# A change to a kernel

A Trainium2 kernel in raw Bass. Each change is traced through the code before it is run; then its result is given, and at the end why.

## The inputs

From the reference program:

~~~python
D_MODEL = 1024
BATCH = 1
SEQ = 256
DEPTH = 1
CHUNK = 64
NORM_EPS = 1e-5
SB_HEADS = 8
SB_HEAD_DIM = 64
SB_WIDTH = SB_HEADS * SB_HEAD_DIM
Q_BLOCK = 128
POOL_WINDOWS = (2, 4, 8, 16)
POOL_GROUPS = len(POOL_WINDOWS)
POOL_GROUP_DIM = 128
POOL_WIDTH = POOL_GROUPS * POOL_GROUP_DIM
MIX_WIDTH = SB_WIDTH + POOL_WIDTH
IN_PROJ_WIDTH = 3 * SB_WIDTH + POOL_WIDTH
N_EXPERTS = 32
TOP_K = 4
D_FF = D_MODEL
SWIGLU_LIMIT = 7.0
SWIGLU_ALPHA = 1.702
EXPERT_BLOCK = 256
kernel_name = "stickbreak_pool_hybrid_moe"
_drawn_inputs = setup_inputs
def setup_inputs(seed: int = 0) -> dict:
    key = jax.random.key(seed)
    ks = jax.random.split(key, 17)
    f32 = jnp.float32
    nrm = lambda k, shape, s: jax.random.normal(k, shape, f32) * s
    L = DEPTH
    return {
        "x": jax.random.normal(ks[0], (BATCH, SEQ, D_MODEL), f32),
        "norm1_g": 1.0 + nrm(ks[1], (L, D_MODEL), 0.02),
        "w_in": nrm(ks[2], (L, D_MODEL, IN_PROJ_WIDTH), D_MODEL ** -0.5),
        "sb_norm_g": 1.0 + nrm(ks[3], (L, SB_WIDTH), 0.02),
        "w_pool": nrm(ks[4], (L, POOL_GROUPS, POOL_GROUP_DIM, POOL_GROUP_DIM), POOL_GROUP_DIM ** -0.5),
        "pool_scale": 1.0 + nrm(ks[5], (L, POOL_GROUPS, POOL_GROUP_DIM), 0.02),
        "w_out": nrm(ks[6], (L, MIX_WIDTH, D_MODEL), MIX_WIDTH ** -0.5),
        "norm2_g": 1.0 + nrm(ks[7], (L, D_MODEL), 0.02),
        "w_router": nrm(ks[8], (L, D_MODEL, N_EXPERTS), D_MODEL ** -0.5),
        "b_router": nrm(ks[9], (L, N_EXPERTS), 0.01),
        "w_gate_up": nrm(ks[10], (L, N_EXPERTS, D_MODEL, 2 * D_FF), D_MODEL ** -0.5),
        "b_gate_up": nrm(ks[11], (L, N_EXPERTS, 2 * D_FF), 0.02),
        "w_down": nrm(ks[12], (L, N_EXPERTS, D_FF, D_MODEL), D_FF ** -0.5),
        "b_down": nrm(ks[13], (L, N_EXPERTS, D_MODEL), 0.02),
        "final_norm_g": 1.0 + nrm(ks[14], (D_MODEL,), 0.02),
    }
def setup_inputs(seed=0):
    import zlib
    import numpy as np
    out = dict(_drawn_inputs(seed))
    spreads = {}
    factors = {'b_router': 2.869, 'b_gate_up': 6.653, 'b_down': 7.547, 'final_norm_g': 2.869}
    for name, (base, spread) in spreads.items():
        noise = np.random.default_rng([zlib.crc32(name.encode()), seed]).standard_normal(out[name].shape)
        drawn = base * np.exp(spread * noise) if base else spread * noise
        out[name] = __import__('jax').numpy.asarray(drawn.astype(out[name].dtype))
    for name, factor in factors.items():
        out[name] = (out[name] * factor).astype(out[name].dtype)
    return out
~~~

## The kernel

This version passes the check below. Parts that the changes do not touch are left out, as marked.

~~~python
from contextlib import ExitStack
import concourse.bass as bass
from concourse import mybir
F32 = mybir.dt.float32
I32 = mybir.dt.int32
BF16 = mybir.dt.bfloat16
ALU = mybir.AluOpType
ACT = mybir.ActivationFunctionType
AX_X = mybir.AxisListType.X
P = 128
EPS = 1e-5
TOP_K = 4
# ... lines 13 to 15 left out
SLOTS = 64
SENTINEL = 2.0e38
TAKEN = 3.0e38
def build(nc, x, norm1_g, w_in, sb_norm_g, w_pool, pool_scale, w_out, norm2_g, w_router, b_router,
          w_gate_up, b_gate_up, w_down, b_down, final_norm_g, out):
    _, S, D = x.shape
    NIN = w_in.shape[2]
    _, NE, _, F2 = w_gate_up.shape
    F = F2 // 2
    SBW = sb_norm_g.shape[1]
    _, NG, GC, _ = w_pool.shape
    HD = 64
    TT = S // P
    KD = D // P
    KF = F // P
    NPAIR = SBW // P
    HALF = 512
    assert (S, D, F, NIN, NE, SBW, NG, GC) == (256, 1024, 1024, 2048, 32, 512, 4, 128)
    CHUNK = 2048
    RING = 16
    UP_CHUNKS = KD
    DOWN_CHUNKS = KF // 2
    PER_EXPERT = UP_CHUNKS + DOWN_CHUNKS
    BODY = 4
    PAIRS = 5
    FIRST = 2 + 2 * PAIRS
    NLOOP = (NE - FIRST) // BODY
    PER_PAIR, PER_BODY = 2 * PER_EXPERT, BODY * PER_EXPERT
    EXTRA = 6
    PLACES = RING + EXTRA
# ... lines 46 to 54 left out
    def slot_of(n, stage="ring"):
        if stage == "first":
            return FIRST_PLACES[n]
        if stage == "pair":
            return PAIR_PLACES[n // 2] + n % 2
        return ROUND[n // 2 % len(ROUND)] + n % 2
# ... lines 61 to 72 left out
    def loads_of(n, stage):
        pair = slot_of(n, stage) // 2
# ... lines 75 to 77 left out
            return (first_signals(pair) + pair_signals(pair, n // 2 + 1)
                    + (PAIR_PLACES[SINGLE_LOAD] // 2 == pair))
        return signals(pair) + n // RING + 1
    LAST_LOADS = [(0, c, 24 + c) for c in range(0, 8, 2)]
# ... lines 82 to 87 stand in the diff
        "bgu": b_gate_up.rearrange("l e (r c) -> (l e) r c", c=HALF),
    }
    with ExitStack() as ctx:
        def sb(name, shape, dt=F32):
            return ctx.enter_context(nc.sbuf_tensor(name, shape, dt))
        def sem(name):
            return ctx.enter_context(nc.semaphore(name))
        ring = sb("ring", [P, RING * CHUNK])
# ... lines 96 to 100 left out
        xres = sb("xres", [P, TT, D])
        late = sb("late", [P, 2 * CHUNK])
        xn = late[:, 0:CHUNK].rearrange("p (a b) -> p a b", a=TT)
# ... lines 104 to 106 left out
        fgrow = late[:, CHUNK:CHUNK + D]
        hid31 = late[:, 3072:3584].rearrange("p (a b) -> p a b", a=4)
        scat_one = [late[:, 3584 + S * r:3584 + S * (r + 1)] for r in range(2)]
        area = sb("area", [P, 10240])
        def part(lo, n, a=None):
            v = area[:, lo:lo + n]
            return v if a is None else v.rearrange("p (a b) -> p a b", a=a)
# ... lines 114 to 120 left out
        win = [part(9280 + 272 * i, 272) for i in range(2)]
        sq = part(9824, S)
        h2T = part(0, KD * S, KD)
        xT = part(0, 1024, KD)
        gatec, upc = [part(1024 + HALF * i, HALF) for i in range(2)]
        hid1 = xT[:, 4:8, :]
        diag = [gatec[:, tt * P:(tt + 1) * P] for tt in range(TT)]
        g2rows = part(7744, 2 * P)[0:4, :]
# ... lines 129 to 136 stand in the diff
        small = wpool[:].rearrange("p g c -> p (g c)")
        def table(lo, n):
            return small[:, TT * lo:TT * (lo + n)].rearrange("p (a b) -> p a b", a=TT)
        lg, lgr = table(0, NE + 4), table(36, NE + 4)
# ... lines 141 to 143 left out
        bias = sb("bias", [P, HALF])
# ... lines 145 to 151 left out
        negtri, negones, before, headmean = [masks[:, P * i:P * (i + 1)] for i in range(4)]
# ... lines 153 to 160 left out
        gateT, bdown, fg = xT[:, 0:2, :], wrouter[:].rearrange("p k e -> p (k e)"), vecs[0:8, :]
# ... lines 162 to 165 left out
        gate = sb("gate", [P, TT, NE])
        rank = sb("rank", [P, TT, NE + 2])
        gtab = sb("gtab", [P, TT, NE // 2 + 1, 3])
        stat = sb("stat", [P, 24])
        negtop, epsc, most, info = stat[:, 16:18], stat[:, 18:19], stat[0:1, 19:21], stat[:, 21:24]
        flag = sb("flag", [1, 2], I32)
        acc = ctx.enter_context(nc.psum_tensor("acc", [P, TT, D], F32))
        bank = [acc[:, b // 2, (b % 2) * HALF:(b % 2 + 1) * HALF] for b in range(4)]
# ... lines 174 to 179 left out
        BG, BU, BY, BM = bank[4], bank[5], bank[6], bank[7]
        x_in = [sem(f"x_in{i}") for i in range(TT)]
        vecs_in = [sem(f"vecs_in{i}") for i in range(4)]
        wpool_in, wrouter_in, brow_in, bdown_in, fg_in = map(
            sem, ("wpool_in", "wrouter_in", "brow_in", "bdown_in", "fg_in"))
        wqk_in = [sem(f"wqk_in{i}") for i in range(8)]
        wv_in, wu_in, wout_in = sem("wv_in"), sem("wu_in"), sem("wout_in")
        six_in, once_in, swap_in = map(sem, ("six_in", "once_in", "swap_in"))
        chunk_in = [sem(f"chunk_in{i}") for i in range(PLACES // 2)]
        pickr_ok, diag_ok, lg_s = map(sem, ("pickr_ok", "diag_ok", "lg_s"))
        bias_in = sem("bias_in")
        chunks_used = sem("chunks_used")
        gain_ok = sem("gain_ok")
        row_c, sel_ok = sem("row_c"), sem("sel_ok")
        out_done = sem("out_done")
        consts, ones_c, pool_c, iota_f, edge_c = map(sem, ("consts", "ones_c", "pool_c", "iota_f", "edge_c"))
        vec_t, vec_c, g1_c = sem("vec_t"), sem("vec_c"), sem("g1_c")
        warm = sem("warm")
        ssq, rtd, rinv, spread_ok, roots_ok, roots_c = map(
            sem, ("ssq", "rtd", "rinv", "spread_ok", "roots_ok", "roots_c"))
        tr, tr_c, tr_a, wrouter_c = map(sem, ("tr", "tr_c", "tr_a", "wrouter_c"))
        qk_ok, v_ok, u_ok, wo_half = map(sem, ("qk_ok", "v_ok", "u_ok", "wo_half"))
        q_c, k_c, v_c, v2_c, u_c = map(sem, ("q_c", "k_c", "v_c", "v2_c", "u_c"))
        win_add, win_out, mix_ok = map(sem, ("win_add", "win_out", "mix_ok"))
        z_ok, t1, t2, t3, l_add, l_ok, zc_ok, a_exp, a_ok, o_ok, o_c, sq_ok, ms_ok = map(
            sem, ("z_ok", "t1", "t2", "t3", "l_add", "l_ok", "zc_ok", "a_exp", "a_ok", "o_ok", "o_c",
                  "sq_ok", "ms_ok"))
        hs_rt, hs_inv, sbn = map(sem, ("hs_rt", "hs_inv", "sbn"))
        pool_ok, poolT_ok = sem("pool_ok"), sem("poolT_ok")
        wo_ok, x2_ok = sem("wo_ok"), sem("x2_ok")
        lp_ok, lp_c, g0_ok, x0_ok = map(sem, ("lp_ok", "lp_c", "g0_ok", "x0_ok"))
        lg_ok, lg_c, mx, ntop, t8, mr, mask_ok, ex_ok, exm_ok, den, gate_ok = map(
            sem, ("lg_ok", "lg_c", "mx", "ntop", "t8", "mr", "mask_ok", "ex_ok", "exm_ok", "den",
                  "gate_ok"))
        maskb_ok, rank_ok, rank_c, cnt_m, flag_ok, gtab_ok, gT_ok, gT_c, bd_ok = map(
            sem, ("maskb_ok", "rank_ok", "rank_c", "cnt_m", "flag_ok", "gtab_ok", "gT_ok", "gT_c",
                  "bd_ok"))
        pick_ok, info_ok, info_c, scat_ok, ga_ok, gb_ok, xa_ok, xb_ok = map(
            sem, ("pick_ok", "info_ok", "info_c", "scat_ok", "ga_ok", "gb_ok", "xa_ok", "xb_ok"))
        gc_ok, uc_ok, sig_ok, t_ok, h_ok, hT_ok, hT_c, y_lo, y_hi, comb_ok = map(
# ... lines 220 to 227 stand in the diff
            return wide[:] if gu == 0 else part(1024, 1024)
        def pair_place(slot):
            if slot >= RING + 4:
                return late[:]
            if slot >= RING:
                return part((slot - RING + 1) * CHUNK, 2 * CHUNK)
            return ring[:, slot * CHUNK:(slot + 2) * CHUNK]
        def place(slot):
            return pair_place(slot & ~1)[:, (slot % 2) * CHUNK:(slot % 2 + 1) * CHUNK]
        def up_w(slot, gu, half):
            if slot == ONCE_PLACE:
                return once_half(gu)[:, half * HALF:(half + 1) * HALF]
# ... lines 240 to 247 stand in the diff
            return xn[:, 0, S * j:S * (j + 1)]
        def rows_of(e, c, n):
            if c < UP_CHUNKS:
                src = rows["wgu"][bass.ds(e * D + (c // 2) * 2 * P, 2 * P), :]
                return src.rearrange("(p s) f -> p s f", s=2)[:, c % 2:c % 2 + n, :]
            c -= UP_CHUNKS
            src = rows["wd"][bass.ds(e * F + (c // 2) * 4 * P, 4 * P), :]
            return src.rearrange("(p s) f -> p s f", s=4)[:, 2 * (c % 2):2 * (c % 2) + 2 * n, :]
        block = ctx.enter_context(nc.Block())
        @block.sync
        def _(sp):
            for tt in range(TT):
                sp.dma_start(xres[:, tt, :], x[0, tt * P:(tt + 1) * P, :]).then_inc(x_in[tt], 16)
            for k in range(KD):
                sp.dma_start(w_qk[:, k, :], w_in[0, k * P:(k + 1) * P, 0:2 * SBW]).then_inc(
                    wqk_in[k], 16)
            for w, col, done in ((w_v, 2 * SBW, wv_in), (w_u, 3 * SBW, wu_in)):
                for c in range(2):
                    sp.dma_start(w[:, 4 * c:4 * c + 4, :],
                                 w_in[0, c * HALF:(c + 1) * HALF, col:col + SBW].rearrange(
                                     "(k p) n -> p k n", p=P)).then_inc(done, 16)
# ... lines 269 to 273 left out
            def load_two(e, c, s):
                src = rows_of(e, c, 2)
                dst = pair_place(s).rearrange("p (s f) -> p s f", s=src.shape[1])
                sp.dma_start(dst, src).then_inc(chunk_in[s // 2], 16)
            def load_one(e, c, s, done=None):
                src = rows_of(e, c, 1)
                dst = place(s).rearrange("p (s f) -> p s f", s=src.shape[1])
                sp.dma_start(dst, src).then_inc(chunk_in[s // 2] if done is None else done, 16)
            def load_once(gu):
                sp.dma_start(once_half(gu).unsqueeze(1),
                             rows_of(*FIRST_PAIR[ONCE], 1)[:, :, gu * F:(gu + 1) * F]).then_inc(once_in, 16)
# ... lines 285 to 329 left out
            def pair_loads(e):
                for p in range(LAST + 1):
                    sp.wait_ge(chunks_used, e * PER_EXPERT + (2 * p + 2))
# ... lines 333 to 338 left out
            def ring_loads():
                e = FIRST - 2
                for j, place_of in enumerate(ROUND):
                    p = LAST if j == len(ROUND) - 1 else PAIR_PLACES.index(place_of)
                    if p > SHARED and j == SHARED:
                        sp.wait_ge(chunks_used, e * PER_EXPERT + 2 * SHARED + 2)
                        load_pair(e, LAST)
                    sp.wait_ge(chunks_used, e * PER_EXPERT + 2 * p + 2)
                    load_two(FIRST + j // 6, j % 6 * 2, place_of)
            def load_expert(e, m0, begun=0):
                for c in range(begun, PER_EXPERT, 2):
                    sp.wait_ge(chunks_used, e * PER_EXPERT + (c + 1) - (RING - 1))
# ... lines 351 to 357 left out
            with sp.Fori(0, NLOOP - 2) as i:
                for r in range(BODY):
                    load_expert(i * BODY + (FIRST + BODY + r), r * PER_EXPERT)
            base = NE - BODY
            for r in range(2):
                load_expert(base + r, r * PER_EXPERT)
            base *= PER_EXPERT
            for r, c, m in LAST_LOADS:
                if m is None:
                    load_two(base // PER_EXPERT + 2 + r, c, RING + c - 4)
# ... lines 368 to 385 stand in the diff
            g.memset(ident[:], 0.0).then_inc(pool_c, 1)
            g.memset(negtri[:], -1.0).then_inc(pool_c, 1)
            g.memset(before[:], 1.0).then_inc(pool_c, 1)
            pool.wait_ge(pool_c, 3)
            g.affine_select(ident[:], ident[:], compare_op=ALU.not_equal, fill=1.0, base=0,
                            pattern=[[-1, P]], channel_multiplier=1).then_inc(consts, 1)
            g.affine_select(negtri[:], negtri[:], compare_op=ALU.is_ge, fill=0.0, base=0,
# ... lines 393 to 408 left out
            for gr in range(NG):
                pool.wait_ge(u_c, gr // 2 + 1)
                src = uT[:, gr, :]
                for lev in range(gr + 1):
# ... lines 413 to 417 left out
                    dst = win[lev % 2]
                    g.tensor_tensor(dst[:, 16:16 + S], src[:, 16:16 + S], src[:, 16 - w:16 - w + S],
                                    ALU.add).then_inc(win_add, 1)
                    n += 1
                    src = dst
        @block.scalar
        def _(act):
# ... lines 425 to 433 left out
            for tt in range(TT):
                act.wait_ge(tr, 2 * tt + 2)
                for k in range(4):
                    a.activation(hT[:, 4 + k, tt * P:(tt + 1) * P],
                                 bank[5 + 2 * tt][:, k * P:(k + 1) * P], ACT.Copy,
                                 scale=G1[:, 4 + k:5 + k]).then_inc(tr_a, 1)
            for tt in range(TT):
                a.activation(xn[:, tt, :], xres[:, tt, :], ACT.Square,
                             accum_out=stat[:, tt:tt + 1]).then_inc(ssq, 1)
                act.wait_ge(ssq, tt + 1)
                a.activation(stat[:, 2 + tt:3 + tt], stat[:, tt:tt + 1], ACT.Sqrt, scale=1.0 / D,
                             bias=epsc[:]).then_inc(rtd, 1)
# ... lines 446 to 481 left out
            def head_root(j):
                act.wait_ge(ms_ok, j + 1)
                lo = 0 if j >= 2 else S
                a.activation(head_rms(j), bank[4 + j % 2][:, lo:lo + S], ACT.Sqrt,
                             bias=epsc[:]).then_inc(hs_rt, 1)
# ... lines 487 to 512 left out
            for r in range(4):
                act.dma_start(bias[32 * r:32 * (r + 1), :], rows["bgu"][:, r, :]).then_inc(bias_in, 16)
            act.wait_ge(x2_ok, 2)
            a.activation(xn[:, 0, :], xres[:, 0, :], ACT.Square, accum_out=stat[:, 4:5]).then_inc(ssq, 1)
            act.wait_ge(ssq, 3)
            a.activation(stat[:, 6:7], stat[:, 4:5], ACT.Sqrt, scale=1.0 / D, bias=epsc[:]).then_inc(rtd, 1)
            act.wait_ge(x2_ok, 3)
            a.activation(xn[:, 1, 0:HALF], xres[:, 1, 0:HALF], ACT.Square,
                         accum_out=stat[:, 5:6]).then_inc(ssq, 1)
            act.wait_ge(ssq, 4)
            a.activation(stat[:, 9:10], stat[:, 5:6], ACT.Copy, scale=1.0 / D, bias=EPS).then_inc(ssq, 1)
            act.wait_ge(tr, 7)
            a.activation(h2T[:, 0:4, P:2 * P], bank[6][:].rearrange("p (k t) -> p k t", k=4),
                         ACT.Copy).then_inc(tr_a, 1)
            act.wait_ge(x2_ok, 5)
            a.activation(xn[:, 1, HALF:D], xres[:, 1, HALF:D], ACT.Square,
                         accum_out=stat[:, 8:9]).then_inc(ssq, 1)
            act.wait_ge(ssq, 6)
            a.activation(stat[:, 7:8], stat[:, 8:9], ACT.Sqrt, scale=1.0 / D,
                         bias=stat[:, 9:10]).then_inc(rtd, 1)
            for tt in range(TT):
                act.wait_ge(ntop, tt + 1)
                a.activation(ex[:, tt, :], lg[:, tt, 0:NE], ACT.Exp,
# ... lines 536 to 543 stand in the diff
                for c in range(2):
                    act.wait_ge(gain_ok, c + 1)
                    a.activation(fgrow[:, c * HALF:(c + 1) * HALF], (BY, BU)[c][:], ACT.Copy).then_inc(
                        gain_c, 1)
            def fast_sigmoid(e):
                act.wait_ge(gc_ok, e + 1)
                a.activation(BG[:], gatec, ACT.Sigmoid, scale=ALPHA).then_inc(sig_ok, 1)
            def fast_hidden(e, dst=hidT):
                act.wait_ge(hT_ok, e + 1)
                a.activation(dst, BG[:].rearrange("p (j t) -> p j t", j=4), ACT.Copy).then_inc(hT_c, 1)
            def rows_out(used, r):
                act.wait_ge(chunks_used, used)
                lo = (r % 2) * SLOTS
                a.activation(ypair[lo:lo + SLOTS, 0:HALF], BY[0:SLOTS, :], ACT.Copy).then_inc(y_lo, 1)
            def fast_expert(e, r, gains=False):
                fast_sigmoid(e)
                if gains:
# ... lines 561 to 566 stand in the diff
                        for hf in range(2):
                            n = e * 4 + (2 * tt + hf + 1)
                            act.wait_ge(gc_ok, n)
                            a.activation(BG[:], gatec, ACT.Sigmoid, scale=ALPHA).then_inc(sig_ok, 1)
                            act.wait_ge(hT_ok, n)
                            a.activation(hidT_all[:, 4 * hf:4 * hf + 4, :],
                                         BG[:].rearrange("p (j t) -> p j t", j=4),
                                         ACT.Copy).then_inc(hT_c, 1)
                            act.wait_ge(hT_c, n)
                def swap(n):
                    act.dma_start(place(RING + 4).rearrange("p (s f) -> p s f", s=1 if n == ONCE else 2),
                                  rows_of(*FIRST_PAIR[n], 1)).then_inc(swap_in, 16)
                act.wait_ge(chunk_in[(RING + 4) // 2], 16)
                swap(ONCE)
                many_expert(0)
                act.wait_ge(n_up, 2)
                swap(22)
                with act.Fori(1, NE) as e:
# ... lines 585 to 590 stand in the diff
                act.wait_ge(hT_c, 1)
                fast_sigmoid(1)
                fast_hidden(1, hid1)
                rows_out(2 * UP_CHUNKS + DOWN_CHUNKS, 0)
                rows_out(2 * PER_EXPERT, 1)
# ... lines 596 to 601 left out
                fast_hidden(NE - 2)
                act.wait_ge(hT_c, NE - 1)
                fast_sigmoid(NE - 1)
                fast_hidden(NE - 1, hid31)
# ... lines 606 to 626 stand in the diff
            v = nc.vector
            v.memset(ones[:], 1.0).then_inc(ones_c, 1)
            v.memset(headmean[:], 0.0).then_inc(edge_c, 1)
            dve.wait_ge(edge_c, 1)
# ... lines 631 to 634 left out
            v.memset(epsc[:], EPS).then_inc(edge_c, 1)
# ... lines 636 to 643 left out
            for g in range(NG):
                v.tensor_scalar(edge[:, g, :], edge[:, g, :], float(WINDOWS[g]), None,
                                ALU.mult).then_inc(edge_c, 1)
            v.memset(gtab[:, :, :, 0:2], 0.0).then_inc(edge_c, 1)
            def choose_bias(e):
                return v.tensor_scalar(sel[:].rearrange("p (a b) -> p a b", a=2),
                                       row_of[:].unsqueeze(2).to_broadcast([P, 2, SLOTS]),
                                       iota[:, bass.ds(e, 1)], None, ALU.is_equal).then_inc(sel_ok, 1)
            dve.wait_ge(row_c, 1)
            v.tensor_scalar(row_of[64:P, :], row_of[64:P, :], -64.0, None, ALU.add).then_inc(row_c, 1)
# ... lines 654 to 874 left out
            v.tensor_tensor(exm, ex, mask, ALU.mult).then_inc(exm_ok, 1)
            dve.wait_ge(exm_ok, 1)
            v.reduce_sum(stat[:, 12:14], exm, AX_X).then_inc(den, 1)
            dve.wait_ge(den, 1)
            dve.wait_ge(warm, 1)
            v.reciprocal(stat[:, 14:16], stat[:, 12:14]).then_inc(den, 1)
            dve.wait_ge(den, 2)
            pick_rows(0, pick0)
            for tt in range(TT):
                v.tensor_scalar(gate[:, tt, :], exm[:, tt, :], stat[:, 14 + tt:15 + tt], None,
                                ALU.mult).then_inc(gate_ok, 1)
            dve.wait_ge(gate_ok, 2)
            dve.wait_ge(pool_c, 5)
            for tt in range(TT):
                v.tensor_copy(gtab[:, tt, 0:NE // 2, 0:2],
                              gate[:, tt, :].rearrange("p (q r) -> p q r", r=2)).then_inc(gtab_ok, 1)
# ... lines 891 to 895 left out
            def swiglu(n, ready, gbank, ubank, gc, uc, sg, tm, hh, before_up=None):
# ... lines 897 to 903 left out
                v.scalar_tensor_tensor(out=upc, in0=upc, scalar=1.0, in1=gatec, op0=ALU.add,
                                       op1=ALU.mult).then_inc(tm, 1)
                dve.wait_ge(tm, n)
                dve.wait_ge(sg, n)
                v.tensor_tensor(upc, upc, BG[:], ALU.mult).then_inc(hh, 1)
            def add_x2():
# ... lines 910 to 918 stand in the diff
                v.tensor_copy(ypair[lo:lo + SLOTS, HALF:D], BY[SLOTS:P, :]).then_inc(y_hi, 1)
            def clamped(e, used):
                swiglu(e + 1, (chunks_used, used), BG, BU, gc_ok, uc_ok, sig_ok, t_ok, h_ok)
            def pair_before_last():
# ... lines 923 to 938 left out
                v.tensor_copy(info_one, BM[:, 0:8]).then_inc(info_c, 1)
                dve.wait_ge(info_c, q + 2)
                for r in range(2):
                    d = v.tensor_scalar(scat_one[r], iota[:], info_one[:, 4 * r + 2:4 * r + 3],
                                        info_one[:, 5 * r:5 * r + 1], ALU.is_equal, ALU.mult)
                d.then_inc(scat_ok, 1)
                rows_out(e, 0)
                e += 1
                clamped(e, e * PER_EXPERT + UP_CHUNKS)
                choose_bias(e + 1)
# ... lines 949 to 954 stand in the diff
                choose_bias(NE - 1)
                used += UP_CHUNKS
# ... lines 957 to 964 stand in the diff
                take_info(0)
                scatter_matrix()
                dve.wait_ge(scat_ok, 1)
                take_info(1)
                scale_rows(1)
                dve.wait_ge(chunks_used, UP_CHUNKS + 2)
# ... lines 971 to 979 left out
            def fast_pair(q):
# ... lines 981 to 985 left out
                dve.wait_ge(scat_ok, q + 1)
# ... lines 987 to 994 left out
            with dve.If(crowded):
                dve.wait_ge(once_in, 32)
                gate_rows()
                for tt in range(TT):
                    v.tensor_scalar(diag[tt], ident[:], stat[:, 6 + tt:7 + tt], None,
                                    ALU.mult).then_inc(diag_ok, 1)
                for tt in range(TT):
                    for dst, lo, n in ((many[0], 0, 4), (many[1], 4, 2), (many[2], 6, 2)):
                        kh, k = lo // 4, lo % 4
                        dve.wait_ge(tr, 10 + 2 * tt + kh)
                        v.tensor_tensor(
                            dst[:, :, tt * P:(tt + 1) * P],
                            bank[4 + 2 * tt + kh][:, k * P:(k + n) * P].rearrange("p (k t) -> p k t", k=n),
                            G2[:, lo:lo + n].unsqueeze(2).to_broadcast([P, n, P]),
                            ALU.mult).then_inc(tr_c, 1)
# ... lines 1010 to 1017 stand in the diff
                            swiglu(e * 4 + (2 * tt + hf + 1), (n_up, e * 2 + (tt + 1)), bank[hf],
                                   bank[2 + hf], gc_ok, uc_ok, sig_ok, t_ok, h_ok,
                                   (sig_ok, e * 4 + (2 * tt + hf + 1)))
                        if tt == TT - 1:
                            choose_bias(e + 1)
# ... lines 1023 to 1036 stand in the diff
                gathered_first(4, 2, BY, g0_ok, 3, x0_ok)
                gathered_first(6, 2, bank[0], gb_ok, 1, xb_ok)
                first_pair()
                with dve.Fori(0, NE // 2 - 3) as i:
# ... lines 1041 to 1059 stand in the diff
            def mm(o, l, r, start=False, stop=False):
                return t.matmul(o, l, r, start=start, stop=stop, skip_group_check=True)
            def keep_warm(n):
                for _ in range(n):
                    mm(bank[3][:], ones[:], ones[:].unsqueeze(1).to_broadcast([P, 4, P]), start=True)
# ... lines 1065 to 1297 left out
            def gather_first(lo, n, dst, done, used=0):
                for k in range(lo, lo + n):
                    for tt in range(TT):
# ... lines 1301 to 1303 left out
                        if used and k == lo and tt == 0:
                            m.then_inc(chunks_used, used)
                m.then_inc(done, 1)
# ... lines 1307 to 1310 left out
            def add_b_down():
                pe.wait_ge(bdown_in, 64)
                for n, (tt, r) in enumerate(((0, 0), (0, 2), (1, 1), (1, 3), (1, 0), (1, 2), (0, 1), (0, 3))):
                    rows = slice(32 * r, 32 * (r + 1))
# ... lines 1315 to 1318 left out
            def chunk_wait(i, m, stage):
                slot = slot_of(m, stage)
                if stage == "first" and m == SIXTH:
                    pe.wait_ge(six_in, 16)
                elif stage == "first" and m == ONCE:
                    pe.wait_ge(once_in, 32)
                elif stage == "first":
                    pe.wait_ge(chunk_in[slot // 2], 16 * loads_of(m, stage))
                else:
                    between = 16 * (pair_signals(slot // 2) if stage == "pair" else PER_BODY // RING)
                    pe.wait_ge(chunk_in[slot // 2], i * between + 16 * loads_of(m, stage))
                return slot
            ring_at = {(r, c + n): m if m is None else m + n for r, c, m in LAST_LOADS for n in range(2)}
            def last_slot(r, c):
                m = ring_at[r, c]
                if m is None:
# ... lines 1335 to 1343 stand in the diff
                    pe.wait_ge(pre_ok, 4)
                pe.wait_ge(scat_ok, q + 1)
                pe.wait_ge(y_lo, 2 * q + 2)
                pe.wait_ge(y_hi, 2 * q + 2)
                for tt in range(TT):
                    for hf in range(2):
                        m = mm(bank[2 * tt + hf][:], scat[:, tt * P:(tt + 1) * P],
# ... lines 1351 to 1353 left out
            def up_step(i, n, stage, k, cols, banks=(BG, BU)):
                slot = chunk_wait(i, n, stage)
# ... lines 1356 to 1377 left out
            def first_pair():
# ... lines 1379 to 1407 left out
                for c in range(DOWN_CHUNKS):
                    if c == 2:
                        turn_hidden(1)
                    down_step(c, chunk_wait(0, 2 * UP_CHUNKS + c, "first"))
# ... lines 1412 to 1418 left out
                for c in range(DOWN_CHUNKS):
                    if c == 2:
                        gather(1, 1, xa_ok, gb_ok)
                    down_step(c, chunk_wait(0, 2 * UP_CHUNKS + DOWN_CHUNKS + c, "first"), hid1)
            def down_step(c, slot, src=hidT, dst=BY):
                for s in range(2):
                    f = 2 * c + s
                    half, j = f // 4, f % 4
                    for hf in range(2):
                        m = mm(dst[hf * SLOTS:(hf + 1) * SLOTS, :],
                               src[:, j, half * SLOTS:(half + 1) * SLOTS], down_w(slot, s, hf),
                               start=(f == 0), stop=(f == KF - 1))
                m.then_inc(chunks_used, 1)
            def final_gain():
                pe.wait_ge(fg_in, 16)
                for c in range(2):
                    for r in range(4):
                        m = mm((BY, BU)[c][:, r * P:(r + 1) * P],
                               ident[0:8, 4 * c + r:4 * c + r + 1].to_broadcast([8, P]), fg,
                               start=(r == 0), stop=(r == 3))
                    m.then_inc(gain_ok, 1)
            def info_of_each(q):
                for r in range(2):
                    for tt in range(TT):
# ... lines 1443 to 1458 stand in the diff
                    for k in range(KD):
                        slot = last_slot(r, k)
                        for gu, b in ((0, BG), (1, BU)):
                            for hf in range(2):
                                m = mm(b[hf * SLOTS:(hf + 1) * SLOTS, :],
                                       xT[:, k, r * SLOTS:(r + 1) * SLOTS], up_w(slot, gu, hf),
                                       stop=(k == KD - 1))
                        m.then_inc(chunks_used, 1)
                pe.wait_ge(sel_ok, e + 1)
                pe.wait_ge(gain_c, 2)
# ... lines 1469 to 1475 left out
                add_bias(BU, 64)
                pe.wait_ge(hT_c, e + 1)
                add_bias(BG, 0)
                up(1)
                for c in range(DOWN_CHUNKS):
                    if c == 2:
                        turn_hidden(e + 1)
# ... lines 1483 to 1494 stand in the diff
                cols = slice((r % 2) * SLOTS, (r % 2 + 1) * SLOTS)
                halves = stage == "pair" and r == 0
                pe.wait_ge(sel_ok, e + 1)
                add_bias(BG, 0)
                add_bias(BU, 64)
# ... lines 1500 to 1503 left out
                for k in range(KD):
                    if halves and k == 4:
                        pe.wait_ge(xb_ok, q + 1)
                    up_step(i, m0 + k, stage, k, cols).then_inc(chunks_used, 1)
# ... lines 1508 to 1526 left out
                for c in range(DOWN_CHUNKS):
                    down_step(c, chunk_wait(i, m0 + UP_CHUNKS + c, stage))
# ... lines 1529 to 1540 left out
            with pe.Else():
# ... lines 1542 to 1554 left out
                def all_tokens(i, r, stage, last=False):
                    e = {"first": r, "pair": i * 2 + (2 + r), "ring": i * BODY + (FIRST + r)}[stage]
                    m0 = r * PER_EXPERT
                    def at(c):
                        if stage == "first":
# ... lines 1560 to 1563 left out
                            slot = chunk_wait(i, n, stage)
# ... lines 1565 to 1568 left out
                    used = (0, UP_CHUNKS)[r] if stage == "first" else PER_EXPERT
                    pe.wait_ge(sel_ok, e + 1)
                    for tt in range(TT):
# ... lines 1572 to 1578 left out
                        for k in range(KD):
                            slot = at(k)
# ... lines 1581 to 1595 left out
                        for f in range(KF):
                            slot = at(UP_CHUNKS + f // 2)
# ... lines 1598 to 1634 left out
~~~

## The check

Each version is built for the chip and then run in the instruction-level simulator with its race detector on. The run must end, and the outputs must be finite and agree with the reference within bounds. A version can fail by a data race, a semaphore race, a deadlock, NaN or inf, wrong values, a read of memory that it has not written, or a refusal by the build. The simulator fills memory that was never written with NaN and refuses most reads of bytes that still belong to an earlier tile.

## Change 1, to the kernel above

~~~diff
--- before.py
+++ after.py
@@ -82,6 +82,7 @@
     LAST_LOADS += [(1, c, 32 + c if c < 4 else None) for c in range(0, 8, 2)]
     LAST_LOADS += [(r, 8 + c, 36 + 4 * r + c) for r in range(2) for c in (0, 2)]
     LAST_SINGLE = 40
+    LAST_PARTS = [(0, 2), (2, 1), (3, 1)]
     rows = {
         "wgu": w_gate_up.rearrange("l e d f -> (l e d) f"),
         "wd": w_down.rearrange("l e f d -> (l e f) d"),
@@ -129,8 +130,12 @@
         wide = sb("wide", [P, D])
         ypair = wide[:]
         def ylast(r, half):
-            c = HALF * (r ^ half)
-            return wide[half * SLOTS:(half + 1) * SLOTS, c:c + HALF]
+            return wide[half * SLOTS:(half + 1) * SLOTS, r * HALF:(r + 1) * HALF]
+        def woven(v, lo=0, n=4):
+            return v.rearrange("p (q g c) -> p g q c", g=2, c=P)[:, :, lo:lo + n, :]
+        def banked(v, lo=0, n=4):
+            return v.rearrange("p (g q c) -> p g q c", g=2, c=P)[:, :, lo:lo + n, :]
+        squares = [banked(part(1024 + HALF * tt, HALF), 0, 2) for tt in range(TT)]
         hidT_all = wide[:].rearrange("p (a b) -> p a b", a=KF)
         wpool = sb("wpool", [P, NG, GC])
         hidT = wpool[:]
@@ -220,8 +225,8 @@
             sem, ("gc_ok", "uc_ok", "sig_ok", "t_ok", "h_ok", "hT_ok", "hT_c",
                   "y_lo", "y_hi", "comb_ok"))
         n_up, n_y, n_acc = map(sem, ("n_up", "n_y", "n_acc"))
-        pre_ok, gain_c, y30, y31, *last_in = map(
-            sem, ("pre_ok", "gain_c", "y30", "y31", "last_in0", "last_in1"))
+        pre_ok, gain_c, y30, y31, part_ok, *last_in = map(
+            sem, ("pre_ok", "gain_c", "y30", "y31", "part_ok", "last_in0", "last_in1", "last_in2"))
         sum_ok, fsq, frt, finv, fmul, fin, fin_a = map(
             sem, ("sum_ok", "fsq", "frt", "finv", "fmul", "fin", "fin_a"))
         def once_half(gu):
@@ -240,8 +245,7 @@
             lo = gu * F + half * HALF
             return place(slot)[:, lo:lo + HALF]
         def down_w(slot, s, half):
-            lo = s * D + half * HALF
-            return place(slot)[:, lo:lo + HALF]
+            return woven(place(slot)[:, s * D:(s + 1) * D])[:, half]
         OUT_PARTS = [(0, 0, 0, HALF), (0, 1, HALF, HALF), (1, 2, 0, HALF), (1, 3, HALF, 2 * P),
                      (1, 7, HALF + 2 * P, 2 * P)]
         def head_rms(j):
@@ -368,18 +372,27 @@
                 elif m < LAST_SINGLE:
                     sp.wait_ge(chunks_used, base + m + 2 - RING)
                     load_two(base // PER_EXPERT + 2 + r, c, slot_of(m))
+                elif m > LAST_SINGLE:
+                    sp.wait_ge(chunks_used, base + m + 2 - RING)
+                    for n, (lo, w) in enumerate(LAST_PARTS):
+                        src = rows_of(NE - 1, c, 2)[:, :, 2 * P * lo:2 * P * (lo + w)]
+                        dst = pair_place(slot_of(m)).rearrange("p (s f) -> p s f", s=4)
+                        sp.dma_start(dst[:, :, 2 * P * lo:2 * P * (lo + w)], src).then_inc(
+                            last_in[n] if n else chunk_in[slot_of(m) // 2], 16)
                 else:
                     for n in range(2):
                         sp.wait_ge(chunks_used, base + m + n + 1 - RING)
                         src = rows_of(NE - 1, c + n, 1)
                         dst = place(slot_of(m) + n).rearrange("p (s f) -> p s f", s=src.shape[1])
                         sp.dma_start(dst, src).then_inc(
-                            last_in[(m - LAST_SINGLE) // 2] if n else chunk_in[slot_of(m) // 2], 16)
+                            last_in[0] if n else chunk_in[slot_of(m) // 2], 16)
             sp.wait_ge(fin, 1)
-            sp.dma_start(out[0, 0:P, :], xn[:, 0, :]).then_inc(out_done, 16)
+            sp.dma_start(out[0, 0:P, HALF:D], xn[:, 0, HALF:D]).then_inc(out_done, 16)
+            sp.wait_ge(fin_a, 1)
+            sp.dma_start(out[0, 0:P, 0:HALF], xn[:, 0, 0:HALF]).then_inc(out_done, 16)
             sp.wait_ge(fin, 2)
             sp.dma_start(out[0, P:2 * P, HALF:D], xn[:, 1, HALF:D]).then_inc(out_done, 16)
-            sp.wait_ge(out_done, 48)
+            sp.wait_ge(out_done, 64)
         @block.gpsimd
         def _(pool):
             g = nc.gpsimd
@@ -536,8 +549,8 @@
                              bias=negtop[:, tt:tt + 1]).then_inc(ex_ok, 1)
             act.wait_ge(lg_ok, 2)
             for r in range(4):
-                act.dma_start(bdown[32 * r:32 * (r + 1), :], b_down[0][:, 2 * P * r:2 * P * (r + 1)]).then_inc(
-                    bdown_in, 16)
+                act.dma_start(bdown[32 * r:32 * (r + 1), :].rearrange("p (q c) -> p q c", c=P),
+                              woven(b_down[0], 2 * (r % 2), 2)[:, r // 2]).then_inc(bdown_in, 16)
             act.wait_ge(flag_ok, 2)
             crowded = act.value_load(flag[0:1, 0:1], min_val=0, max_val=1)
             def last_gains():
@@ -561,6 +574,20 @@
                     last_gains()
                 fast_hidden(e)
                 rows_out((e + 1) * PER_EXPERT, r)
+            def final_root():
+                for tt in range(TT):
+                    act.wait_ge(sum_ok, tt + 1)
+                    a.activation(squares[tt], banked(acc[:, tt, :], 0, 2), ACT.Square,
+                                 accum_out=stat[:, 8 + tt:9 + tt]).then_inc(fsq, 1)
+                act.wait_ge(fsq, 2)
+                a.activation(stat[:, 12:14], stat[:, 8:10], ACT.Copy, scale=1.0 / D, bias=EPS).then_inc(fsq, 1)
+                for tt in range(TT):
+                    act.wait_ge(sum_ok, tt + 3)
+                    a.activation(squares[tt], banked(acc[:, tt, :], 2, 2), ACT.Square,
+                                 accum_out=stat[:, 4 + tt:5 + tt]).then_inc(fsq, 1)
+                    act.wait_ge(fsq, tt + 4)
+                    a.activation(stat[:, 10 + tt:11 + tt], stat[:, 4 + tt:5 + tt], ACT.Sqrt, scale=1.0 / D,
+                                 bias=stat[:, 12 + tt:13 + tt]).then_inc(frt, 1)
             with act.If(crowded):
                 def many_expert(e):
                     for tt in range(TT):
@@ -585,6 +612,7 @@
                     many_expert(e)
                 last_gains()
                 a.activation(stat[:, 15:16], epsc[:], ACT.Sqrt).then_inc(warm, 1)
+                final_root()
             with act.Else():
                 fast_sigmoid(0)
                 fast_hidden(0)
@@ -606,21 +634,14 @@
                 a.activation(stat[:, 15:16], epsc[:], ACT.Sqrt).then_inc(warm, 1)
                 act.wait_ge(chunks_used, NE * PER_EXPERT - DOWN_CHUNKS)
                 a.activation(ylast(0, 0), BY[0:SLOTS, :], ACT.Copy).then_inc(y30, 1)
-                act.wait_ge(chunks_used, NE * PER_EXPERT)
-                a.activation(ylast(1, 0), BM[0:SLOTS, :], ACT.Copy).then_inc(y31, 1)
-            for tt in range(TT):
-                act.wait_ge(sum_ok, tt + 1)
-                if tt == 1:
-                    act.wait_ge(fmul, 1)
-                a.activation(xn[:, tt, :], acc[:, tt, :], ACT.Square,
-                             accum_out=stat[:, 8 + tt:9 + tt]).then_inc(fsq, 1)
-                act.wait_ge(fsq, tt + 1)
-                a.activation(stat[:, 10 + tt:11 + tt], stat[:, 8 + tt:9 + tt], ACT.Sqrt,
-                             scale=1.0 / D, bias=epsc[:]).then_inc(frt, 1)
+                act.wait_ge(part_ok, 1)
+                a.activation(wide[:, HALF:HALF + 2 * P], BM[:, 0:2 * P], ACT.Copy).then_inc(y31, 1)
+                final_root()
+            act.wait_ge(finv, 1)
+            a.activation(xn[:, 0, 0:HALF], xn[:, 0, 0:HALF], ACT.Copy, scale=stat[:, 10:11]).then_inc(fin_a, 1)
             act.wait_ge(finv, 2)
-            a.activation(xn[:, 1, 0:HALF], xres[:, 1, 0:HALF], ACT.Copy,
-                         scale=stat[:, 11:12]).then_inc(fin_a, 1)
-            act.wait_ge(fin_a, 1)
+            a.activation(xn[:, 1, 0:HALF], xn[:, 1, 0:HALF], ACT.Copy, scale=stat[:, 11:12]).then_inc(fin_a, 1)
+            act.wait_ge(fin_a, 2)
             act.dma_start(out[0, P:2 * P, 0:HALF], xn[:, 1, 0:HALF]).then_inc(out_done, 16)
         @block.vector
         def _(dve):
@@ -910,9 +931,8 @@
                 dve.wait_ge(bd_ok, 8)
                 for tt in range(TT):
                     for hf in range(2):
-                        b = bank[2 * tt + hf]
-                        v.tensor_tensor(b, b, xres[:, tt, hf * HALF:(hf + 1) * HALF], ALU.add).then_inc(
-                            pre_ok, 1)
+                        b = bank[2 * tt + hf].rearrange("p (q c) -> p q c", c=P)
+                        v.tensor_tensor(b, b, woven(xres[:, tt, :])[:, hf], ALU.add).then_inc(pre_ok, 1)
             def rows_out(e, r, used=None):
                 dve.wait_ge(chunks_used, (e + 1) * PER_EXPERT if used is None else used)
                 lo = (r % 2) * SLOTS
@@ -949,6 +969,11 @@
                 gathered(q + 1, 0, ga_ok, xa_ok)
                 gathered(q + 1, 1, gb_ok, xb_ok)
                 rows_out(e, 1)
+            def gained(tt, lo=0):
+                dve.wait_ge(gain_c, 2)
+                dve.wait_ge(sum_ok, tt + lo + 1)
+                v.tensor_tensor(woven(xn[:, tt, :], lo, 2), banked(acc[:, tt, :], lo, 2), woven(fgrow, lo, 2),
+                                ALU.mult).then_inc(fmul, 1)
             def last_pair():
                 used = (NE - 2) * PER_EXPERT + UP_CHUNKS
                 clamped(NE - 2, used)
@@ -957,8 +982,13 @@
                 clamped(NE - 1, used)
                 dve.wait_ge(chunks_used, used + DOWN_CHUNKS)
                 v.tensor_copy(ylast(0, 1), BY[SLOTS:P, :]).then_inc(y30, 1)
-                dve.wait_ge(chunks_used, used + 2 * DOWN_CHUNKS)
-                v.tensor_copy(ylast(1, 1), BM[SLOTS:P, :]).then_inc(y31, 1)
+                dve.wait_ge(y31, 1)
+                dve.wait_ge(part_ok, 2)
+                v.tensor_copy(wide[:, HALF + 2 * P:HALF + 3 * P], BM[:, 2 * P:3 * P]).then_inc(y31, 1)
+                gained(0)
+                dve.wait_ge(part_ok, 3)
+                v.tensor_copy(wide[:, HALF + 3 * P:D], BM[:, 3 * P:HALF]).then_inc(y31, 1)
+                gained(1)
             def first_pair():
                 pick_rows(1)
                 swiglu(1, (chunks_used, UP_CHUNKS), BG, BU, gc_ok, uc_ok, sig_ok, t_ok, h_ok)
@@ -1010,8 +1040,9 @@
                 dve.wait_ge(bd_ok, 8)
                 for tt in range(TT):
                     for hf in range(2):
-                        rows = xres[:, tt, hf * HALF:(hf + 1) * HALF]
-                        v.tensor_tensor(rows, rows, bank[2 * tt + hf], ALU.add).then_inc(n_acc, 1)
+                        rows = woven(xres[:, tt, :])[:, hf]
+                        v.tensor_tensor(rows, rows, bank[2 * tt + hf].rearrange("p (q c) -> p q c", c=P),
+                                        ALU.add).then_inc(n_acc, 1)
                 with dve.Fori(0, NE) as e:
                     for tt in range(TT):
                         for hf in range(2):
@@ -1023,14 +1054,17 @@
                         dve.wait_ge(n_y, e * 2 + (tt + 1))
                         dve.wait_ge(n_acc, e * 4 + (2 * tt + 4))
                         for hf in range(2):
+                            rows = woven(xres[:, tt, :])[:, hf]
                             v.scalar_tensor_tensor(
-                                out=xres[:, tt, hf * HALF:(hf + 1) * HALF], in0=bank[5 + hf][:],
-                                scalar=gate[:, tt, bass.ds(e, 1)],
-                                in1=xres[:, tt, hf * HALF:(hf + 1) * HALF], op0=ALU.mult,
+                                out=rows, in0=bank[5 + hf].rearrange("p (q c) -> p q c", c=P),
+                                scalar=gate[:, tt, bass.ds(e, 1)], in1=rows, op0=ALU.mult,
                                 op1=ALU.add).then_inc(n_acc, 1)
                 dve.wait_ge(n_acc, 4 * NE + 4)
                 for tt in range(TT):
-                    v.tensor_copy(acc[:, tt, :], xres[:, tt, :]).then_inc(sum_ok, 1)
+                    d = v.tensor_copy(banked(acc[:, tt, :]), woven(xres[:, tt, :]))
+                d.then_inc(sum_ok, 4)
+                for tt in range(TT):
+                    gained(tt)
             with dve.Else():
                 gathered_first(2, 2, bank[1], ga_ok, 1, xa_ok)
                 choose_bias(1)
@@ -1041,19 +1075,16 @@
                     fast_pair(i + 1)
                 pair_before_last()
                 last_pair()
-            def final_inverse(tt):
+            def finished(tt):
                 dve.wait_ge(frt, tt + 1)
                 v.reciprocal(stat[:, 10 + tt:11 + tt], stat[:, 10 + tt:11 + tt]).then_inc(finv, 1)
                 dve.wait_ge(finv, tt + 1)
-            dve.wait_ge(gain_c, 2)
-            dve.wait_ge(sum_ok, 2)
-            v.tensor_tensor(xres[:, 1, 0:HALF], bank[2], fgrow[:, 0:HALF], ALU.mult).then_inc(fmul, 1)
-            final_inverse(0)
-            v.scalar_tensor_tensor(out=xn[:, 0, :], in0=acc[:, 0, :], scalar=stat[:, 10:11], in1=fgrow,
-                                   op0=ALU.mult, op1=ALU.mult).then_inc(fin, 1)
-            final_inverse(1)
-            v.scalar_tensor_tensor(out=xn[:, 1, HALF:D], in0=bank[3], scalar=stat[:, 11:12],
-                                   in1=fgrow[:, HALF:D], op0=ALU.mult, op1=ALU.mult).then_inc(fin, 1)
+                v.tensor_scalar(xn[:, tt, HALF:D], xn[:, tt, HALF:D], stat[:, 10 + tt:11 + tt], None,
+                                ALU.mult).then_inc(fin, 1)
+            gained(0, 2)
+            gained(1, 2)
+            finished(0)
+            finished(1)
         @block.tensor
         def _(pe):
             t = nc.tensor
@@ -1335,9 +1366,12 @@
                     pair = (RING + c - 4) // 2
                     pe.wait_ge(chunk_in[pair], 16 * (signals(pair) + 1))
                     return RING + c - 4
-                if m > LAST_SINGLE and m % 2:
-                    pe.wait_ge(last_in[(m - LAST_SINGLE) // 2], 16)
+                if m == LAST_SINGLE + 1:
+                    pe.wait_ge(last_in[0], 16)
                     return slot_of(m)
+                if m > LAST_SINGLE + 1:
+                    pe.wait_ge(last_in[1], 16)
+                    pe.wait_ge(last_in[2], 16)
                 return chunk_wait(NLOOP - 1, m, "ring")
             def combine(q, wait_x2=False):
                 if wait_x2:
@@ -1443,16 +1477,23 @@
                         m = mm(BM[:, 4 * r:4 * r + 3], pick_one[r][:, tt, :], gtab[:, tt, q, :],
                                start=(r == 0 and tt == 0), stop=(r == 1 and tt == 1))
                 m.then_inc(info_ok, 1)
-            def combine_one(r, tiles=range(TT)):
-                pe.wait_ge(scat_ok, NE // 2)
-                pe.wait_ge((y30, y31)[r], 2)
+            def combine_one(r, tiles=range(TT), lo=0, n=4, done=None):
+                cols = slice(lo * P, (lo + n) * P)
                 for tt in tiles:
                     for hf in range(2):
-                        m = mm(bank[2 * tt + hf], scat_one[r][hf * SLOTS:(hf + 1) * SLOTS,
-                                                              tt * P:(tt + 1) * P],
-                               ylast(r, hf), stop=(r == 1))
-                    if r == 1:
-                        m.then_inc(sum_ok, 1)
+                        m = mm(bank[2 * tt + hf][:, cols], scat_one[r][hf * SLOTS:(hf + 1) * SLOTS,
+                                                                       tt * P:(tt + 1) * P],
+                               ylast(r, hf)[:, cols], stop=(r == 1))
+                    if done is not None:
+                        m.then_inc(done, 1)
+            def last_part(n, slot):
+                lo, w = LAST_PARTS[n]
+                cols = slice(lo * P, (lo + w) * P)
+                for f in range(KF // 2, KF):
+                    for hf in range(2):
+                        m = mm(BM[hf * SLOTS:(hf + 1) * SLOTS, cols], hid31[:, f % 4, SLOTS:2 * SLOTS],
+                               down_w(slot + f // 2 - 2, f % 2, hf)[:, lo:lo + w, :], stop=(f == KF - 1))
+                m.then_inc(part_ok, 1)
             def last_pair():
                 e = NE - 2
                 def up(r):
@@ -1483,12 +1524,24 @@
                     down_step(c, last_slot(0, UP_CHUNKS + c))
                 pe.wait_ge(info_c, NE // 2)
                 pe.wait_ge(hT_c, e + 2)
-                for c in range(DOWN_CHUNKS):
-                    if c == 2:
-                        combine_one(0, (0,))
-                    down_step(c, last_slot(1, UP_CHUNKS + c), hid31, BM)
+                down_step(0, last_slot(1, UP_CHUNKS), hid31, BM)
+                pe.wait_ge(scat_ok, NE // 2)
+                pe.wait_ge(y30, 2)
+                combine_one(0, (0,))
+                down_step(1, last_slot(1, UP_CHUNKS + 1), hid31, BM)
                 combine_one(0, (1,))
-                combine_one(1)
+                slot = chunk_wait(NLOOP - 1, ring_at[1, UP_CHUNKS + 2], "ring")
+                last_part(0, slot)
+                pe.wait_ge(last_in[1], 16)
+                last_part(1, slot)
+                pe.wait_ge(y31, 1)
+                combine_one(1, range(TT), 0, 2, sum_ok)
+                pe.wait_ge(last_in[2], 16)
+                last_part(2, slot)
+                pe.wait_ge(y31, 2)
+                combine_one(1, range(TT), 2, 1)
+                pe.wait_ge(y31, 3)
+                combine_one(1, range(TT), 3, 1, sum_ok)
             def fast_expert(i, r, q, stage, last=False):
                 e = q * 2 + r % 2
                 m0 = r * PER_EXPERT
~~~

### Trace

1. The hunks, in order.
 - LAST_PARTS = [(0,2),(2,1),(3,1)] is new.
 - `ylast` moves to `wide[half rows, r*512:(r+1)*512]`; `woven`, `banked` and `squares` (area 1024:2048) are new.
 - `part_ok` and `last_in2` are new semaphores.
 - `down_w` returns a woven [P,4,128] view.
 - The sync loads for m=42 become three DMAs. The output becomes four DMAs, with `out_done` waited to 64.
 - The `bdown` load is woven.
 - ACT gets `final_root`, a BM copy of columns 0:256, and in-place scaling of `xn`.
 - DVE gets `gained`, `finished`, woven residual adds, and two BM copies counted in `y31`.
 - PE gets `last_slot` changes, `combine_one` with column ranges, `last_part`, and a new tail.

2. Weave. Half g, position (q,c) of a bank holds original column 256q+128g+c. `down_w` gives that order as [P,4,128] into a 512-column output; `keep_warm` already pairs a [P,4,128] moving view with a 512-column bank. The bias load for r uses g=r//2 and q from 2(r%2): r=3 gives g=1, q=2,3, so columns 640:768 and 896:1024. The lines of `add_b_down` that place r are left out. The residual enters as `woven(xres[:, tt, :])[:, hf]`. `gained` undoes the weave with `woven(xn, lo, 2)` against `banked(acc, lo, 2)`, both [P,2,2,128]. The values agree.

3. Loads of the last chunks. m=42 is (r=1, c=10). `rows_of(NE-1,10,2)` gives [P,4,1024], and the parts cover row columns 0:512, 512:768 and 768:1024, which are q 0-1, 2 and 3. They signal `chunk_in`, `last_in[1]` and `last_in[2]`. PE waits `chunk_wait`, then `last_in[1]`, then `last_in[2]`, each before the matching `last_part`. m=41 keeps `last_in[0]`. Every part is waited for by its own semaphore.

4. Accumulation in BM. `down_step(0)` starts BM at f=0 over all 512 columns and both 64-row halves; `down_step(1)` adds f=2,3. `last_part(n)` runs f=4..7, with slot+f//2-2 giving slot, slot, slot+1, slot+1, and hid31 columns 64:128. No further start occurs, so no bits are cleared. The sums are complete.

5. Could the tail hang? PE waits y31≥1 (ACT, after `part_ok` 1), then 2 (DVE, after y31 1 and `part_ok` 2), then 3 (DVE, after `gained(0)` and `part_ok` 3). `gained(0)` needs `sum_ok` 1, which PE gives after y31≥1 alone. PE gives `part_ok` 3 before waiting y31≥2. `sum_ok` reaches 1 and 2 from the first combine, 3 and 4 from the last. In the crowded branch one increment of 4 serves. There is no cycle.

6. Semaphore order. `y31` has two incrementing engines, but DVE does `dve.wait_ge(y31, 1)` before its own increments, so each value has one meaning. `fsq` is ACT only: 2 squares, a Copy to 3, then 4 and 5, matching `tt + 4`. `out_done` has four DMAs, 64.

7. Same-engine data. `finished(0)` scales xn[:,0,512:1024], written by `gained(0,2)`, and waits only `finv`. The reciprocal follows both `gained` calls on DVE's strict FIFO, and the wait on its completion stands between. ACT reads xn[:,0,0:512] after finv≥1, behind the same chain. `squares` is rewritten in the second ACT loop after `act.wait_ge(fsq, 2)`. gatec and upc have had their last use, since hT_c and the last down step precede `sum_ok`.

8. Does PE stay out of BM while ACT reads it? After `last_part(0)` gives `part_ok` 1, ACT runs `a.activation(wide[:, HALF:HALF + 2 * P], BM[:, 0:2 * P], ...)` on all 128 partitions. PE meanwhile meets only `pe.wait_ge(last_in[1], 16)` and runs `last_part(1)`, writing BM columns 256:384 on both 64-row halves. The bytes are disjoint, but it is one bank in all four quadrants. The Trainium skill's PSUM page states that TensorE-write against ScalarE-read in the same bank and quadrant collides even at disjoint columns, with no arbitration. `pe.wait_ge(y31, 1)` comes only after `last_part(1)`. Nothing orders the pair.

9. The same with DVE. After `part_ok` 2 and y31 1, DVE copies BM 256:384 while PE may run `last_part(2)` into BM 384:512, which is held only by `last_in[2]`. `pe.wait_ge(y31, 2)` follows it. This is unordered again. In the old tail the whole of BM was finished first, and ACT and DVE took opposite 64-partition halves.

10. The accumulator banks. At `sum_ok` 1, ACT squares `banked(acc[:, 0, :], 0, 2)` from banks 0 and 1, and DVE's `gained(0)` reads the same columns; neither waits on the other. At y31≥2 PE runs `combine_one(1, range(TT), 2, 1)` into banks 0..3. That y31 increment was issued before `gained(0)`, and no PE wait names `fsq` or `fmul`. So PE writes and the two readers can meet in bank 0. The removed `if tt == 1: act.wait_ge(fmul, 1)` had kept ACT off bank 2 while DVE read it; the printed new code has no substitute. The crowded branch has the ACT and DVE pairing too: after `sum_ok` jumps to 4, both read banks 0 and 1 at once.

11. Is there a hidden reason that such pairs are allowed? OUT_PARTS sends the last quarter of tile 1 to bank 7 rather than bank 3, consistent with splitting a result across banks to read one while writing the other. swiglu and the ACT sigmoid hand BG over by gc_ok and sig_ok. The printed code keeps engines apart by bank up to this change.

12. Legality. `gained` uses three free dimensions, with one PSUM input and two SBUF tensors from partition 0. PSUM copies are fp32. `bank[5 + hf].rearrange` drops a `[:]`; the definition of banks 4 to 7 is left out, so that stays open.

13. Weighing: arithmetic, counts and waits hold. The unordered same-bank accesses start with BM, ACT reading against PE writing, then banks 0 and 1 among PE, ACT and DVE. Whether the BM pair overlaps in time depends on when the part DMA lands, but nothing orders it either way; the ACT and DVE reads of banks 0 and 1 start from the same `sum_ok` value. The forecast is a PSUM bank conflict, with the doubt that a byte-level detector would see disjoint columns and plain reads.

Verdict before the run: it fails with a data race (chance of passing: 35 in 100).

### Result

The version failed with a data race.

~~~text
PsumBankConflict: PSUM bank conflict (core 0): Activation READ(bank7) and the earlier PE WRITE(bank7) both use PSUM bank 7, partitions 0-31, and nothing orders them: the earlier instruction is PE instruction #2396 and engine Activation is only synchronized with PE instructions through #2389.
Prior Instruction I-3142 :  PE Matmult out=[dt.float32@bank7_set+256:[[512, 64], [1, 128]]] in=[dt.float32@ring_set+19968:[[32768, 128], [1, 128]], dt.float32@late_set+3520:[[4096, 128], [1, 64]]] start_tensor_calc=False stop_tensor_calc=True tile_size=(128, 64) tile_position=(0, 0) 
Current Instruction I-953 : ACT Activation wait:S[part_ok]>=1 out=[dt.float32@wide_set+512:[[1024, 128], [1, 256]]] in=[dt.float32@bank7_set:[[512, 128], [1, 256]], 0, 1, 0] func=ActivationFunctionType.Copy  update:S[y31]++1
~~~

## Trying a fix

Step 8 found it: PE #2396 is a `last_part(1)` matmul at bank 7 columns 256:384, ACT I-953 the `part_ok` 1 copy. Steps 9 and 10 name the other unordered pairs. The repair must alternate engines on bank 7 and banks 0..3, in both branches.

~~~diff
--- before.py
+++ after.py
@@ -584,4 +584,5 @@
                 for tt in range(TT):
                     act.wait_ge(sum_ok, tt + 3)
+                    act.wait_ge(fmul, tt + 1)
                     a.activation(squares[tt], banked(acc[:, tt, :], 2, 2), ACT.Square,
                                  accum_out=stat[:, 4 + tt:5 + tt]).then_inc(fsq, 1)
@@ -973,4 +974,5 @@
                 dve.wait_ge(gain_c, 2)
                 dve.wait_ge(sum_ok, tt + lo + 1)
+                dve.wait_ge(fsq, tt + 3 * lo // 2 + 1)
                 v.tensor_tensor(woven(xn[:, tt, :], lo, 2), banked(acc[:, tt, :], lo, 2), woven(fgrow, lo, 2),
                                 ALU.mult).then_inc(fmul, 1)
@@ -1534,10 +1536,11 @@
                 last_part(0, slot)
                 pe.wait_ge(last_in[1], 16)
+                pe.wait_ge(y31, 1)
                 last_part(1, slot)
-                pe.wait_ge(y31, 1)
                 combine_one(1, range(TT), 0, 2, sum_ok)
                 pe.wait_ge(last_in[2], 16)
+                pe.wait_ge(y31, 2)
                 last_part(2, slot)
-                pe.wait_ge(y31, 2)
+                pe.wait_ge(fmul, 2)
                 combine_one(1, range(TT), 2, 1)
                 pe.wait_ge(y31, 3)
~~~

Bank 7 now alternates write and read. On banks 0..3 DVE follows each square through `fsq` 1, 2, 4, 5, ACT's later squares follow `fmul`, and PE resumes after `fmul` 2, which both branches can reach. No cycle appears: `gained(1)` needs `part_ok` 3, given before PE waits for `fmul`. The risk is a fault in the untested tail, such as the multi-dimensional squares or a left-out `add_b_down` line; it weighs less than the ordering gained. Chance of passing: 82 in 100.

The patched version passed the check.

The run confirms the cause in simulation (not run on a chip), and the patch cures it. It gives up `last_part` overlapping the copies. `fmul` 2 follows `y31` 3, so the split combine no longer starts early; `gained(1)` before the `part_ok` 3 wait is another place. "Must alternate" is false: separate banks also serve. "The other unordered pairs" omits `gained(tt, 2)` beside the later squares. No added wait was tested alone.

## Why change 1 failed

The deciding rule stands in the message and on the Trainium skill's PSUM page: engines must be ordered per bank and 32-partition quadrant, disjoint columns included. Before the change, ACT and DVE waited until all of BM was finished and read opposite 64-partition halves.

A chip would be harmed where the two overlap: the PSUM page measured PSUM_COLLISION and wrong reads for a TensorE write beside a ScalarE read, disjoint columns included.

The trace in hindsight. Step 8 decided it.

Step 11 is false in "keeps engines apart by bank": ACT's `BY[0:SLOTS, :]` and DVE's `BY[SLOTS:P, :]` share BY and are apart by partitions 0-63 and 64-127. Step 7's "waits only `finv`" is also inexact: `finished` first does `dve.wait_ge(frt, tt + 1)`, which leaves the step's conclusion as it was.

The doubt in step 13 about a byte-level detector is settled for a write beside a read: disjoint columns were reported. The `bank[5 + hf].rearrange` doubt of step 12 is settled, since this version was built with that line and reached the simulator.

The faults of steps 9 and 10 were not run alone. The patched version orders them all. Steps 2 and 12 touch left-out lines; step 11 infers from OUT_PARTS.

To carry over. When a change lets one engine evacuate finished columns of a PSUM tile while PE still writes the rest, check each reader and writer per bank and 32-partition quadrant, not per column, and look for a wait before the next matmul into that bank and quadrant. Two reads by ACT and DVE in one bank and quadrant need an order too.
